# A change to a kernel

A Trainium2 kernel in raw Bass. Each change is traced through the code before it is run; then its result is given, and at the end why.

## The inputs

From the reference program:

~~~python
D_MODEL = 1024
BATCH = 1
SEQ = 1024
DEPTH = 1
RET_HEADS = 4
RET_QK_DIM = D_MODEL // RET_HEADS
RET_V_DIM = 2 * RET_QK_DIM
RET_QK_WIDTH = RET_HEADS * RET_QK_DIM
RET_V_WIDTH = RET_HEADS * RET_V_DIM
RET_CHUNK = 128
ROPE_BASE = 10000.0
LRU_WIDTH = D_MODEL
LRU_BLOCK = 256
LRU_BLOCKS = LRU_WIDTH // LRU_BLOCK
LRU_CONV = 4
LRU_C = 8.0
FFN_HIDDEN = ((8 * D_MODEL // 3 + 255) // 256) * 256
FFN_CONV = 3
NORM_EPS = 1e-6
GN_EPS = 1e-5
IN_SIZES = (RET_QK_WIDTH, RET_QK_WIDTH, RET_V_WIDTH, RET_V_WIDTH, LRU_WIDTH, LRU_WIDTH, D_MODEL, D_MODEL)
IN_WIDTH = sum(IN_SIZES)
SPLIT_POINTS = [int(v) for v in np.cumsum(IN_SIZES)[:-1]]
kernel_name = "hybrid_retention_rglru_convffn"
_drawn_inputs = setup_inputs
def setup_inputs(seed: int = 0) -> dict:
    key = jax.random.key(seed)
    ks = jax.random.split(key, 24)
    f = jnp.float32
    def nrm(k, shape, scale):
        return jax.random.normal(k, shape, f) * scale
    u = jax.random.uniform(ks[12], (DEPTH, LRU_WIDTH), f, 0.9, 0.999)
    a0 = u ** (1.0 / LRU_C)
    return {
        "x": nrm(ks[0], (BATCH, SEQ, D_MODEL), 1.0),
        "in_norm_g": 1.0 + nrm(ks[1], (DEPTH, D_MODEL), 0.02),
        "w_in": nrm(ks[2], (DEPTH, D_MODEL, IN_WIDTH), D_MODEL ** -0.5),
        "ret_gn_g": 1.0 + nrm(ks[3], (DEPTH, RET_V_WIDTH), 0.02),
        "w_ret_o": nrm(ks[4], (DEPTH, RET_V_WIDTH, D_MODEL), RET_V_WIDTH ** -0.5),
        "lru_conv_w": nrm(ks[5], (DEPTH, LRU_CONV, LRU_WIDTH), LRU_CONV ** -0.5),
        "lru_conv_b": nrm(ks[6], (DEPTH, LRU_WIDTH), 0.02),
        "lru_w_a": nrm(ks[7], (DEPTH, LRU_BLOCKS, LRU_BLOCK, LRU_BLOCK), LRU_BLOCK ** -0.5),
        "lru_b_a": nrm(ks[8], (DEPTH, LRU_BLOCKS, LRU_BLOCK), 0.02),
        "lru_w_i": nrm(ks[9], (DEPTH, LRU_BLOCKS, LRU_BLOCK, LRU_BLOCK), LRU_BLOCK ** -0.5),
        "lru_b_i": nrm(ks[10], (DEPTH, LRU_BLOCKS, LRU_BLOCK), 0.02),
        "lru_a_param": jnp.log(a0) - jnp.log1p(-a0),
        "w_rnn_o": nrm(ks[13], (DEPTH, LRU_WIDTH, D_MODEL), LRU_WIDTH ** -0.5),
        "w_out": nrm(ks[14], (DEPTH, D_MODEL, D_MODEL), D_MODEL ** -0.5),
        "ffn_norm_g": 1.0 + nrm(ks[15], (DEPTH, D_MODEL), 0.02),
        "w_up": nrm(ks[16], (DEPTH, D_MODEL, 2 * FFN_HIDDEN), D_MODEL ** -0.5),
        "ffn_conv_w": nrm(ks[17], (DEPTH, FFN_CONV, 2 * FFN_HIDDEN), FFN_CONV ** -0.5),
        "ffn_conv_b": nrm(ks[18], (DEPTH, 2 * FFN_HIDDEN), 0.02),
        "w_down": nrm(ks[19], (DEPTH, FFN_HIDDEN, D_MODEL), FFN_HIDDEN ** -0.5),
        "final_norm_g": 1.0 + nrm(ks[20], (D_MODEL,), 0.02),
    }
def setup_inputs(seed=0):
    import zlib
    import numpy as np
    out = dict(_drawn_inputs(seed))
    spreads = {}
    factors = {'in_norm_g': 3.117,
     'ret_gn_g': 8.0,
     'lru_b_a': 54.286,
     'lru_b_i': 40.632,
     'ffn_norm_g': 11.371,
     'ffn_conv_b': 11.302,
     'final_norm_g': 8.7,
     'lru_conv_b': 3.65}
    for name, (base, spread) in spreads.items():
        noise = np.random.default_rng([zlib.crc32(name.encode()), seed]).standard_normal(out[name].shape)
        drawn = base * np.exp(spread * noise) if base else spread * noise
        out[name] = __import__('jax').numpy.asarray(drawn.astype(out[name].dtype))
    for name, factor in factors.items():
        out[name] = (out[name] * factor).astype(out[name].dtype)
    return out
~~~

## The kernel

This version passes the check below. Parts that the changes do not touch are left out, as marked.

~~~python
import concourse.bass as bass
from concourse import mybir
F32 = mybir.dt.float32
F32R = mybir.dt.float32r
ALU = mybir.AluOpType
ACT = mybir.ActivationFunctionType
P = 128
D = 1024
S = 1024
KT = D // P
HALF = 512
HEADS = 4
# ... lines 13 to 25 left out
D_W = ["b11", "t4", "t2", "t1", "t3", "b22", "b21"]
# ... lines 27 to 35 left out
IN_BLOCKS = 28
W_T, W_L, W_P, W_U, W_C = IN_BLOCKS, 4 * IN_BLOCKS + 1, 7 * IN_BLOCKS, 4 * IN_BLOCKS, 4 * IN_BLOCKS
# ... lines 38 to 40 left out
HI, LO = 0, 1
# ... lines 42 to 54 left out
O_W = ["b11", "b21", "t2", "t1", "b22", "t3", "t4"]
# ... lines 56 to 91 left out
def build(nc, a):
# ... lines 93 to 181 left out
    A11, A12, A22, S2, S1, S3, S4 = 0, 6, 4, 2, 5, 1, 3
    s3f, e = at("s3f", [P, 4, HALF], F32, A + 48 * K1)
    s1f, _ = at("s1f", [P, 4, HALF], F32, e)
    a22f, e = at("a22f", [P, 4, HALF], F32, R0)
    fst, _ = at("fst", [P, 2, 2, 4 + S], F32, e)
    t4x, _ = at("t4x", [P, 2, 4, P], F32R, e)
# ... lines 188 to 194 left out
    U_P1, U_U1, U_P5, U_U2 = 0, 1, 2, 3
# ... lines 196 to 220 left out
    names = """alone const_in cs_in xt0 xt1 xt2 xt3 xt4 xt5 xt6 xt7 raw0 raw1 whi0 whi1 wsp0 wsp1 blk0 blk1 ini
        wa_in wa_hi wa_lo xt1_in xt1_f rb rb_ps
        ss_done std_done rs_done xn_done tr_ps nhi_done nsp_done
# ... lines 224 to 228 left out
        mx_in0 mx_in1 mx_in2 mx_in3 mx_mul mx_f o_ps o_s x_re q_st q_hi o_act x1_done x1_st x1_st2 x1_st3
          a22_in xs_hi xs_lo  s2_f s1_f
        fraw0 fraw1 f_t13 f_t2 f_t4 f_hi f_lo f_pr f_u f_c tap0 tap1 conv_done g_silu a_mul h_st2
        dwr0 dwr1 dw_hi dw_lo dh_hi dh_lo d_b d_ps d_add tq_in tq_st tq_out
         """.split()
    sem = {n: nc.alloc_semaphore(n) for n in names}
    fraw, dwr = ([sem[n + "0"], sem[n + "1"]] for n in ("fraw", "dwr"))
# ... lines 236 to 247 left out
 "whole": ("wa_lo", 1), "neg_in": ("rb_ps", 1), "a12_in": ("rb", 4), "a11_in": ("q_hi", 4), "s4_f": ("nsp_done", 16), "s3_f": ("nhi_done", 16), "out_t": ("sp_st", 2), "out_done": ("const_in", 32)}
# ... lines 249 to 265 left out
    def split_hi(act, pair, slot, n=BE):
        act.wait_ge(raw_in[slot], pair * 32 + 32)
        act.wait_ge(blk[slot], pair + 1)
        act.activation(ws[:, slot, HI, 0:n], raw[:, slot, 0:n], ACT.Copy).then_inc(w_hi[slot], 1)
# ... lines 270 to 280 left out
        pe.matmul(out, w(HI), x(HI), start=first, stop=False, skip_group_check=True)
        pe.matmul(out, w(HI), x(LO), start=False, stop=False, skip_group_check=True)
        return pe.matmul(out, w(LO), x(HI), start=False, stop=last, skip_group_check=True)
    def feature_jobs(pe, slot, src, bank0, before, done, around=None, late_first=False):
# ... lines 285 to 308 left out
    PRODUCTS = [(E_B11, A11), (E_B21, A12), (E_T4, A22), (E_T2, S2), (E_T1, S1), (E_T3, S3), (E_B22, S4)]
# ... lines 310 to 313 left out
    IN_PREP = {"b1": 1, "t4": 2, "t2": 3, "t13": 4, "b22": 5}
# ... lines 315 to 324 left out
    PREP = {(0, "b1"): 1, (1, "b1"): 2, (0, "t4"): 3, (0, "t2"): 4, (1, "t4"): 5, (0, "t13"): 6, (1, "t2"): 7,
            (0, "b22"): 8, (1, "t1"): 9, (1, "t3"): 10, (1, "b22"): 11}
    STEADY = {"b1": 1, "t4": 2, "t13": 3, "t2": 4, "b22": 4}
# ... lines 328 to 332 left out
    COPIES = {(0, U_P1): 1, (0, U_U1): 2, (1, U_P1): 3, (0, U_P5): 4, (0, U_U2): 5, (1, U_P5): 6, (1, U_U1): 7, (1, U_U2): 8}
# ... lines 334 to 361 left out
    def raw_view(u):
        return raw[:, u, :].rearrange("p (k c) -> p k c", k=KT)
    def raw_half(u, cols):
        return raw_view(u)[:, :, cols].rearrange("p (h k) c -> p h k c", h=2)
    M0, M1 = slice(0, P), slice(P, 2 * P)
# ... lines 367 to 410 left out
    with block:
        @block.sync
        def _(sp_):
# ... lines 414 to 430 left out
            sp_.wait_ge(sem["xn_done"], 4)
# ... lines 432 to 586 left out
            def reto_w(i):
# ... lines 588 to 593 left out
                if name[0] == "t":
                    src = scr_q[{"t3": 0, "t1": 1, "t2": 2, "t4": 3}[name], k.start * P:k.stop * P, :]
# ... lines 596 to 647 left out
            def out_w(i):
# ... lines 649 to 653 left out
                if name[0] == "t":
                    src = scr_o[{"t3": 0, "t1": 1, "t2": 2, "t4": 3}[name], k.start * P:k.stop * P, :]
# ... lines 656 to 660 left out
            def load_up(b, u, quarters=range(2)):
                v = w_up.rearrange("(k p) n -> p k n", p=P)
                for q in quarters:
                    sp_.dma_start(raw_view(u)[:, 4 * q:4 * q + 4, :], v[:, 4 * q:4 * q + 4, ds(up_column(b, u), BC)]
                                  ).then_inc(fraw[u], 16)
# ... lines 666 to 710 left out
            def down_w(i):
# ... lines 712 to 717 left out
                if name[0] == "t":
                    src = scr_t[{"t3": 0, "t1": 1, "t2": 2, "t4": 3}[name], k0 * P:(k0 + n) * P, :]
# ... lines 720 to 752 left out
            sp_.wait_ge(sem["x1_st3"], 16)
# ... lines 754 to 784 left out
        def _(pool):
# ... lines 786 to 886 left out
            for j in range(4):
                pool.wait_ge(sem["x1_done"], x1_count(2 * j + 1))
                pool.dma_start(x1_rows[:, 2 * j:2 * j + 2, :], x1[:, 2 * j:2 * j + 2, :]).then_inc(
                    sem[("x1_st", "x1_st", "x1_st2", "x1_st3")[j]], 16)
# ... lines 891 to 895 left out
        def _(pe):
# ... lines 897 to 899 left out
            for t in range(4):
                pe.wait_ge(sem["xn_done"], t + 1)
# ... lines 902 to 925 left out
            def in_product(b, q, u):
# ... lines 927 to 936 left out
                elif q == 2:
                    pe.wait_ge(sem["f_lo"], in_prepared(b, "t4"))
# ... lines 939 to 945 left out
                elif q == 4:
                    if early and b == 0:
                        pe.wait_ge(sem["q_st"], 7)
                    pe.wait_ge(sem["f_lo"], in_prepared(b, "t13"))
# ... lines 950 to 1162 left out
            pe.wait_ge(sem["xn_done"], 8)
# ... lines 1164 to 1181 left out
            def block_waits(b, q, u):
# ... lines 1183 to 1189 left out
                elif q == 2:
                    pe.wait_ge(sem["f_lo"], prepared(b, "t4") + W_L)
                    if not (isinstance(b, int) and b < 2):
                        pe.wait_ge(sem["f_c"], b * 4 - 5 + W_C)
                elif q == 3:
                    pe.wait_ge(sem["f_lo"], prepared(b, "t2") + W_L)
                    pe.wait_ge(sem["f_u"], copied(b, U_P1) + W_U)
                elif q == 4:
                    pe.wait_ge(sem["f_lo"], prepared(b, "t1" if isinstance(b, int) and b == 1 else "t13") + W_L)
# ... lines 1199 to 1218 left out
            pe.wait_ge(sem["xn_done"], 12)
# ... lines 1220 to 1233 left out
            part(1, 2, 1, w=t4x)
# ... lines 1235 to 1274 left out
        def _(act):
# ... lines 1276 to 1286 left out
            def turned_hi(k):
                act.wait_ge(sem["tr_ps"], k + 1)
                act.activation(ax(HI, k, 0), ps[:, k, :], ACT.Copy,
                               scale=prm[:, PRM["in_g"] + k:PRM["in_g"] + k + 1]).then_inc(sem["nhi_done"], 1)
            def late_hi(k):
                act.wait_ge(sem["xt1_f"], k + 1)
                act.activation(ax(HI, k, 1), xt1[:, k, :], ACT.Copy).then_inc(sem["nhi_done"], 1)
# ... lines 1294 to 1296 left out
            act.activation(ws[:, 0, HI, 0:BE // 2], raw[:, 0, 0:BE // 2], ACT.Copy).then_inc(sem["wa_hi"], 1)
# ... lines 1298 to 1302 left out
            act.activation(ws[:, 0, HI, BE // 2:], raw[:, 0, BE // 2:], ACT.Copy).then_inc(w_hi[0], 1)
# ... lines 1304 to 1324 left out
            def prep_hi(b, u, group):
                if group == "b1":
                    src, dst = raw_half(u, M0), wx[:, E_B11:E_B21 + 1, HI, :, :]
                elif group == "t4":
                    src, dst = raw_view(u)[:, 4:8, M0], wx[:, E_T4, HI, :, :]
                elif group == "t13":
# ... lines 1331 to 1337 left out
                elif group == "t2":
                    src, dst = raw_view(u)[:, 0:4, M1], wx[:, E_T2, HI, :, :]
                else:
                    src, dst = raw_view(u)[:, 4:8, M1], wx[:, E_B22, HI, :, :]
                act.activation(dst, src, ACT.Copy).then_inc(sem["f_hi"], 1)
            def comb_hi(dst, src, step):
                act.wait_ge(sem["q_st"], step)
                act.activation(dst, src[:, :, :], ACT.Copy).then_inc(sem["q_hi"], 1)
# ... lines 1346 to 1358 left out
            act.wait_ge(sem["f_t4"], 1)
            prep_hi(0, 0, "t4")
# ... lines 1361 to 1365 left out
            prep_hi(0, 0, "t13")
            def in_copy(b, u, which):
# ... lines 1368 to 1371 left out
                act.activation(ub[:, which, :], ps[:, 4 * u + BANKS[q], :], ACT.Copy).then_inc(sem["f_u"], 1)
            IN_FUNC = {"g": ACT.Silu, "m": ACT.Sigmoid, "gr": ACT.Gelu_apprx_tanh}
            def in_out(b):
# ... lines 1375 to 1380 left out
                if kind == "g":
                    for m in range(2):
                        act.wait_ge(sem["o_act"], ACTED[b] + m + 1)
                        c = PRM["gn_g"] + (IN_COL[b] - COL_G) // P + m
                        act.activation(ost[:, u, m, :], ost[:, u, m, :], ACT.Copy, scale=prm[:, c:c + 1]).then_inc(
# ... lines 1386 to 1389 left out
            in_copy(0, 0, U_P1)
            comb_hi(sc4[:, LO, :, :], caf, 7)
            prep_hi(0, 0, "b22")
            for b in range(IN_BLOCKS):
                u, more = b % 2, b + 1 < IN_BLOCKS
                early = b == 0 or IN_KIND[b - 1] == "xr"
                if b:
# ... lines 1397 to 1400 left out
                    in_copy(b, u, U_P1)
                if more:
# ... lines 1403 to 1408 left out
                    act.wait_ge(sem["f_t4"], b + 2)
                    act.wait_ge(sem["f_pr"], produced(b, 2, True))
                    prep_hi(b + 1, 1 - u, "t4")
# ... lines 1412 to 1420 left out
                if more:
                    act.wait_ge(sem["f_t13"], b + 2)
                    act.wait_ge(sem["f_pr"], produced(b, 5, True))
                    prep_hi(b + 1, 1 - u, "t13")
            def evac_v(i, half, tiles):
                n = i - V_PAIRS[0]
                for t in tiles:
# ... lines 1428 to 1431 left out
                    act.activation(ost[:, half, t // 2, (t % 2) * HALF:(t % 2 + 1) * HALF], ps[:, t, :], ACT.Copy,
# ... lines 1433 to 1438 left out
            for n in range(LRU_BLOCKS):
# ... lines 1440 to 1450 left out
                act.activation(gws[:, HI, :], graw[:, :], ACT.Copy).then_inc(sem["gw_hi"], 1)
# ... lines 1452 to 1454 left out
                act.activation(xcs[:, HI, :, :], xc[:, u, :, :], ACT.Copy).then_inc(sem["x_hi"], 1)
# ... lines 1456 to 1481 left out
            def yr_hi(t):
                act.wait_ge(sem[f"ys_in{t % 2}"], 16 * (t // 2 + 1))
                alone(act)
                act.activation(yr[:, :, HI, t, :], stg[:, t % 2, :].rearrange("p (h c) -> p h c", h=2), ACT.Copy).then_inc(sem["ys_hi"], 1)
# ... lines 1486 to 1499 left out
            def qk_hi(r):
# ... lines 1501 to 1504 left out
                act.activation(qkvs[:, slot, HI, QK_COLS], qkv[:, slot, QK_COLS], ACT.Copy).then_inc(sem["qhi"], 1)
            def v_hi(r):
                slot = r % 2
                act.activation(qkvs[:, slot, HI, V_COLS], qkv[:, slot, V_COLS], ACT.Copy).then_inc(sem["vhi"], 1)
# ... lines 1509 to 1520 left out
            def first_b1_hi(b):
                act.wait_ge(fraw[b], 32)
                act.activation(bx[:, b, :, HI, :, :], raw_half(b, M0), ACT.Copy).then_inc(sem["f_hi"], 1)
            def reto_w_hi(i):
# ... lines 1525 to 1530 left out
                act.activation(wsr[u][:, HI, :, :], out_raw(i), ACT.Copy).then_inc(late_sem("rw_hi"), 1)
            R_LOADS = {0: "y11", 1: "y22", 6: "y12"}
            R_FROM = {2: (1, "s2"), 3: (0, "s1"), 4: (2, "s3"), 5: (1, "s4")}
            def reto_y_hi(i):
# ... lines 1535 to 1542 left out
                act.activation(ysr[u][:, HI, :, :], yq[q][:, k, :], ACT.Copy).then_inc(late_sem("ry_hi"), 1)
# ... lines 1544 to 1550 left out
            for r in range(32):
# ... lines 1552 to 1554 left out
                act.activation(ktm[:, slot, HI, :], ps[:, 1, 0:QK], ACT.Copy).then_inc(sem["km_hi"], 1)
                act.wait_ge(sem["sc_mk"], r + 1)
                act.activation(scs[:, slot, HI, :], sc[:, slot, :], ACT.Copy).then_inc(sem["sc_hi"], 1)
                if 1 <= r < 31:
                    qk_hi(r + 1)
                if r:
                    deviation(r - 1)
                if 1 <= r < 31:
                    v_hi(r + 1)
                if r:
                    normalise(r - 1)
                if j < 7:
                    act.wait_ge(sem["t_done"], h * 7 + j + 1)
                    act.activation(state_s[:, slot, HI, :, :], state[:, :, :], ACT.Copy).then_inc(sem["s_hi"], 1)
                if j == 3 and h < 3:
                    pair, s_ = rnno_pair(h + 1)
                    act.wait_ge(raw_in[s_], pair * 32 + 32)
                    act.wait_ge(blk[s_], pair + 1)
                    act.activation(ws[:, s_, HI, 0:BE // 2], raw[:, s_, 0:BE // 2], ACT.Copy).then_inc(late_sem("w_hi_a"), 1)
                if j == 5 and h < 3:
                    pair, s_ = rnno_pair(h + 1)
                    act.activation(ws[:, s_, HI, BE // 2:], raw[:, s_, BE // 2:], ACT.Copy).then_inc(w_hi[s_], 1)
                if r == 29:
                    reto_w_hi(0)
                if r == 31:
                    reto_y_hi(0)
            reto_w_hi(1)
            reto_y_hi(1)
            deviation(31)
            normalise(31)
            def reto_copy(p):
                half, n = ((1, 0), (0, 0), (1, 1), (0, 1))[p]
                act.wait_ge(*late_count("r_b", 4 * p + 4))
                for q in range(2):
                    act.activation(yacc[:, 4 * n + 2 * q:4 * n + 2 * q + 2, half * HALF:(half + 1) * HALF],
                                   ps[:, D_BANK[p] + 2 * q:D_BANK[p] + 2 * q + 2, :], ACT.Copy).then_inc(sem["r_cp"], 1)
            def out_y_hi(i):
                p, c, k = out_at(i)
                u = i % 2
                act.wait_ge(*((sem["mx_f"], 2 * c + 2), (sem["mx_f"], 6 + 2 * c), (sem["o_s"], 2 * c + 2), (sem["o_s"], c + 5),
                              (sem["o_s"], c + 7), (sem["o_s"], 2 * c + 1), (sem["mx_f"], 10 + 2 * c))[p])
                act.activation(ysr[u][:, HI, :, :], mq[:, O_FORM[p], k, :], ACT.Copy).then_inc(late_sem("ry_hi"), 1)
            for i in range(2, R_CHUNKS):
                reto_w_hi(i)
                reto_y_hi(i)
                if i in (5, 9, 13, 17):
                    reto_copy(i // 4 - 1)
            def norm2(t):
                act.wait_ge(sem["x1_done"], x1_count(t))
                norm_scale_act(act, x1, t, sem["ss_done"], sem["std_done"], xn1, KT)
            for i in range(R_CHUNKS, R_CHUNKS + O_CHUNKS):
                reto_w_hi(i)
                out_y_hi(i)
                if i == R_CHUNKS + 9:
                    first_b1_hi(0)
                elif i == R_CHUNKS + 10:
                    first_b1_hi(1)
                if i == R_CHUNKS + 11:
                    norm2(0)
                    norm2(1)
                elif i == R_CHUNKS + 12:
                    norm2(2)
                    norm2(3)
            half_of = [None]
            gcol = [prm[:, PRM["ffn_g"] + k:PRM["ffn_g"] + k + 1] for k in range(KT)]
            def turned(n):
                act.wait_ge(sem["tr_ps"], 8 + n)
            def s_hi(slot, src, ready):
                for c in range(2):
                    ready(c)
                    act.activation(xs[:, slot, HI, 2 * c:2 * c + 2, :], src[:, 2 * c:2 * c + 2, :], ACT.Copy).then_inc(
                        sem["xs_hi"], 1)
            for k in range(4):
                turned(k + 1)
                act.activation(a11f[:, k, :], ps[:, k, :], ACT.Copy, scale=gcol[k]).then_inc(late_sem("a11_in"), 1)
            s_hi(A11, a11f, lambda c: act.wait_ge(*late_count("a11_in", 2 * c + 2)))
            norm2(4)
            for k in range(4):
                turned(4 + k + 1)
                act.activation(a12f[:, k, :], ps[:, k, :], ACT.Copy, scale=gcol[4 + k]).then_inc(late_sem("a12_in"), 1)
            norm2(5)
            act.wait_ge(sem["x1_st"], 32)
            s_hi(A12, a12f, lambda c: act.wait_ge(*late_count("a12_in", 2 * c + 2)))
            for t in range(6, 8):
                norm2(t)
# ... lines 1640 to 1645 stand in the diff
                act.wait_ge(sem["f_pr"], produced(b, q) + W_P)
                if isinstance(b, int) and b == 1:
                    if which == U_U1:
                        dst = u1x
                        act.wait_ge(sem["xs_lo"], 14)
                    else:
                        act.wait_ge(sem["f_c"], {U_P1: 1, U_P5: 2, U_U2: 3}[which] + W_C)
# ... lines 1653 to 1667 stand in the diff
            s_hi(S1, s1f, lambda c: act.wait_ge(sem["s1_f"], c + 1))
            s_hi(S3, s3f, lambda c: act.wait_ge(*late_count("s3_f", 2 * c + 2)))
            copy_u(0, 0, U_U1)
            prep_hi(1, 1, "t2")
            copy_u(1, 1, U_P1)
            copy_u(0, 0, U_P5)
            prep_hi(0, 0, "b22")
            prep_hi(1, 1, "t1")
            act.wait_ge(sem["xs_lo"], 12)
            s_hi(S4, a12f, lambda c: act.wait_ge(*late_count("s4_f", c + 1)))
            copy_u(0, 0, U_U2)
            prep_hi(1, 1, "t3")
            copy_u(1, 1, U_P5)
            copy_u(1, 1, U_U1)
            act.wait_ge(sem["f_pr"], produced(0, 6) + W_P)
            prep_hi(1, 1, "b22")
            def conv_first(b, u):
                for m in range(2):
                    act.wait_ge(sem["f_c"], b * 4 + (3 + m) + W_C)
                    if u == 0:
                        if not (isinstance(b, int) and b == 0):
                            act.wait_ge(sem["a_mul"], b // 2 if isinstance(b, int) else half_of[0])
                    elif not (isinstance(b, int) and b == 1):
                        act.wait_ge(sem["h_st2"], (b - 1) * 8)
                    c = (b + m) if u == 0 else (b + (21 + m))
                    act.activation((vt if u else gt)[:, m, :], fst[:, u, m, 4:], ACT.Identity,
                                   scale=prm[:, ds(c * 3 + (2 + PRM["fconv_w"]), 1)],
                                   bias=prm[:, ds(c + PRM["fconv_b"], 1)]).then_inc(sem["tap0"], 1)
            def silu_gate(b):
                for m in range(2):
                    act.wait_ge(sem["conv_done"], b * 2 + (m + 1))
                    act.activation(gt[:, m, :], gt[:, m, :], ACT.Silu).then_inc(sem["g_silu"], 1)
            def next_b1_hi(b, u):
                act.wait_ge(fraw[1 - u], (b + 1 if u else b) * 16 + 32)
                act.wait_ge(sem["f_pr"], produced(b, 1) + W_P)
                prep_hi(b + 1, 1 - u, "b1")
            def next_t4_hi(b, u):
                act.wait_ge(sem["f_t4"], b + 2 + W_T)
                act.wait_ge(sem["f_pr"], produced(b, 2) + W_P)
                prep_hi(b + 1, 1 - u, "t4")
            def next_t13_hi(b, u):
                act.wait_ge(sem["f_t13"], b + 2 + W_T)
                act.wait_ge(sem["f_pr"], produced(b, 5) + W_P)
                prep_hi(b + 1, 1 - u, "t13")
            conv_first(0, 0)
            next_b1_hi(1, 1)
            copy_u(1, 1, U_U2)
            next_t4_hi(1, 1)
            next_t13_hi(1, 1)
            def steady(b, u, more=True):
                second = isinstance(b, int) and b == 2
                act.wait_ge(sem["f_t2"], b + 1 + W_T)
                act.wait_ge(sem["f_pr"], produced(b - 1, 6) + W_P)
                prep_hi(b, u, "t2b22")
                if second:
                    copy_u(b, u, U_P1)
                conv_first(b - 1, 1 - u)
                if not second:
                    copy_u(b, u, U_P1)
                if second:
                    next_b1_hi(b, u)
                    copy_u(b, u, U_U1)
                    copy_u(b, u, U_P5)
                    next_t4_hi(b, u)
                    silu_gate(0)
                else:
                    if more:
                        next_b1_hi(b, u)
                        next_t4_hi(b, u)
                    else:
                        down_w_hi(0)
                    copy_u(b, u, U_U1)
                    copy_u(b, u, U_P5)
                    if not more:
                        down_h_hi(0)
                    if u:
                        silu_gate(b - 1)
                copy_u(b, u, U_U2)
                if more:
                    next_t13_hi(b, u)
            def down_w_hi(i):
# ... lines 1749 to 1755 left out
                act.activation(wsd[u][:, HI, 0:n, :], raw[:, u, 0:n * HALF].rearrange("p (k c) -> p k c", k=n), ACT.Copy
# ... lines 1757 to 1761 left out
            def down_h_hi(i):
# ... lines 1763 to 1775 left out
                act.activation(hsd[u][:, HI, 0:n, :], hq[q][:, k0:k0 + n, :], ACT.Copy).then_inc(sem["dh_hi"], 1)
# ... lines 1777 to 1805 left out
        def _(dve):
# ... lines 1807 to 1822 left out
            for t in range(4):
                norm_apply_dve(dve, x_in, xn_in, t, sem["std_done"], sem["rs_done"], sem["xn_done"])
# ... lines 1825 to 1838 left out
                dve.reciprocal(rms_rs[:, t:t + 1], rms_rs[:, t:t + 1]).then_inc(sem["rs_done"], 1)
                dve.wait_ge(sem["rs_done"], t + 1)
# ... lines 1841 to 1866 left out
            def combine_t13(b, u, loaded=None):
                r = raw_view(u)
                if loaded:
                    dve.wait_ge(*loaded)
                else:
                    dve.wait_ge(fraw[u], (b - u) * 16 + 32)
                dve.tensor_tensor(tt[u][:, :, :, :], raw_half(u, M1), r[:, 0:4, :].rearrange("p k (m c) -> p m k c", m=2),
                                  ALU.subtract).then_inc(sem["f_t13"], 1)
            def combine_t2(b, u, w_t=W_T):
                r = raw_view(u)
                dve.wait_ge(sem["f_t13"], b + 1 + w_t)
                dve.tensor_tensor(r[:, 0:4, M1], r[:, 4:8, M1], tt[u][:, 0, :, :], ALU.subtract).then_inc(sem["f_t2"], 1)
            def combine_t4(b, u, w_t=W_T, lo=None):
                r = raw_view(u)
                dve.wait_ge(sem["f_t2"], b + 1 + w_t)
                dve.wait_ge(sem["f_lo"], lo if lo else prepared(b, "b1") + W_L)
                dve.tensor_tensor(r[:, 4:8, M0], r[:, 4:8, M0], r[:, 0:4, M1], ALU.subtract).then_inc(sem["f_t4"], 1)
            def prep_lo(b, u, group, hi_count=None):
                first = isinstance(b, int) and b < 2 and hi_count is None
                dve.wait_ge(sem["f_hi"], hi_count if hi_count else prepared(b, "t2" if group == "t2b22" else group) + W_L)
                if group == "b1":
                    src, dst, hi = raw_half(u, M0), wx[:, E_B11:E_B21 + 1, LO, :, :], wx[:, E_B11:E_B21 + 1, HI, :, :]
                elif group == "t4" and first and b == 1:
                    src, dst, hi = raw_view(u)[:, 4:8, M0], t4x[:, LO, :, :], t4x[:, HI, :, :]
                elif group == "t4":
                    src, dst, hi = raw_view(u)[:, 4:8, M0], wx[:, E_T4, LO, :, :], wx[:, E_T4, HI, :, :]
                elif group == "t13":
                    src, dst, hi = tt[u][:, :, :, :], wx[:, E_T1:E_T3 + 1, LO, :, :], wx[:, E_T1:E_T3 + 1, HI, :, :]
                elif group == "t1":
                    src, dst, hi = tt[u][:, 0, :, :], wx[:, E_T1, LO, :, :], wx[:, E_T1, HI, :, :]
                elif group == "t3":
                    src, dst, hi = tt[u][:, 1, :, :], wx[:, E_T3, LO, :, :], wx[:, E_T3, HI, :, :]
                elif group == "t2b22":
                    src, dst, hi = raw_half(u, M1), wx[:, E_T2:E_B22 + 1, LO, :, :], wx[:, E_T2:E_B22 + 1, HI, :, :]
                elif group == "t2":
                    src, dst, hi = raw_view(u)[:, 0:4, M1], wx[:, E_T2, LO, :, :], wx[:, E_T2, HI, :, :]
                else:
                    src, dst, hi = raw_view(u)[:, 4:8, M1], wx[:, E_B22, LO, :, :], wx[:, E_B22, HI, :, :]
                dve.tensor_tensor(dst, src, hi.bitcast(F32), ALU.subtract).then_inc(sem["f_lo"], 1)
# ... lines 1906 to 1943 left out
            combine_t13(0, 0, (raw_in[0], IN_PAIRS[0] * 32 + 32))
# ... lines 1945 to 1951 left out
            prep_lo(0, 0, "b1", 1)
            combine_t4(0, 0, 0, 1)
# ... lines 1954 to 1956 left out
            prep_lo(0, 0, "t4", 2)
            prep_lo(0, 0, "t2", 3)
            step_done(6)
            comb_lo(sc1[:, LO, :, :], cbf, sc1[:, HI, :, :], 3)
            prep_lo(0, 0, "t13", 4)
            comb_lo(sc4[:, HI, :, :], caf, sc4[:, LO, :, :], 4)
            prep_lo(0, 0, "b22", 5)
# ... lines 1964 to 1967 left out
            def in_c(b, u, n):
                pair, kind = in_pair(b)[0], IN_KIND[b]
                if n == 0:
# ... lines 1971 to 1977 left out
                    m, half, x, y = 0, 0, ps[:, 4 * u + 1, :], ub[:, U_P1, :]
# ... lines 1979 to 1995 left out
            for b in range(IN_BLOCKS):
                u, more, before = b % 2, b + 1 < IN_BLOCKS, IN_KIND[b - 1] if b else None
                if b:
                    prep_lo(b, u, "t2b22", in_prepared(b, "t2"))
                if more:
                    pair, slot = in_pair(b + 1)
                    combine_t13(b + 1, 1 - u, (raw_in[slot], pair * 32 + 32))
# ... lines 2003 to 2008 left out
                if more:
                    prep_lo(b + 1, 1 - u, "b1", in_prepared(b + 1, "b1"))
                    combine_t4(b + 1, 1 - u, 0, in_prepared(b + 1, "b1"))
                    prep_lo(b + 1, 1 - u, "t4", in_prepared(b + 1, "t4"))
# ... lines 2013 to 2022 left out
                if more:
                    prep_lo(b + 1, 1 - u, "t13", in_prepared(b + 1, "t13"))
# ... lines 2025 to 2127 left out
            def first_b1_lo(b):
                dve.wait_ge(sem["f_hi"], prepared(b, "b1") + W_L)
                dve.tensor_tensor(bx[:, b, :, LO, :, :], raw_half(b, M0), bx[:, b, :, HI, :, :].bitcast(F32),
# ... lines 2131 to 2232 left out
            def reto_last(t):
                dve.wait_ge(*late_count("r_ps", t + 1))
                dve.tensor_tensor(yacc[:, t, HALF:], yacc[:, t, HALF:], ps[:, t, :], ALU.add).then_inc(sem["acc"], 1)
            def out_y_lo(i):
                p, c, k = out_at(i)
                u = i % 2
                dve.wait_ge(*late_count("ry_hi", i + 1))
                dve.tensor_tensor(ysr[u][:, LO, :, :], mq[:, O_FORM[p], k, :], ysr[u][:, HI, :, :].bitcast(F32),
                                  ALU.subtract).then_inc(late_sem("ry_lo"), 1)
            def out_lo(i):
                reto_w_lo(i)
                out_y_lo(i)
            def out_s3(c):
                k = slice(2 * c, 2 * c + 2)
                dve.wait_ge(sem["mx_f"], 14 + 2 * c)
                dve.wait_ge(*late_count("ry_lo", R_CHUNKS + c + 1))
                dve.tensor_tensor(mq[:, Q_A11, k, :], mq[:, Q_A11, k, :], mq[:, Q_A21, k, :], ALU.subtract).then_inc(sem["o_s"], 1)
            def out_s2(c):
                k = slice(2 * c, 2 * c + 2)
                dve.wait_ge(sem["o_s"], 2 * c + 1)
                dve.tensor_tensor(mq[:, Q_S2, k, :], mq[:, Q_A22, k, :], mq[:, Q_A11, k, :], ALU.subtract).then_inc(sem["o_s"], 1)
            def out_s1(c):
                k = slice(2 * c, 2 * c + 2)
                dve.wait_ge(sem["o_s"], 2 * c + 2)
                dve.tensor_tensor(mq[:, Q_A21, k, :], mq[:, Q_A21, k, :], mq[:, Q_A22, k, :], ALU.add).then_inc(sem["o_s"], 1)
            def out_s4(c):
                k = slice(2 * c, 2 * c + 2)
                dve.wait_ge(sem["o_s"], 2 * c + 2)
                dve.wait_ge(*late_count("ry_lo", R_CHUNKS + 2 + c + 1))
                dve.tensor_tensor(mq[:, Q_A12, k, :], mq[:, Q_A12, k, :], mq[:, Q_S2, k, :], ALU.subtract).then_inc(sem["o_s"], 1)
            def out_add(p, half, n, q):
                dve.wait_ge(sem["o_ps"], 4 * p + 2 * q + 2)
                dve.wait_ge(sem["x_re"], 16 * half + 16)
                t, bank, cols = 4 * half + 2 * q, O_BANK[p] + 2 * q, slice(n * HALF, (n + 1) * HALF)
                dve.tensor_tensor(x1[:, t:t + 2, cols], x1[:, t:t + 2, cols], ps[:, bank:bank + 2, :], ALU.add
                                  ).then_inc(sem["x1_done"], 1)
            def out_last(t):
                p = len(O_W) - 1
                dve.wait_ge(sem["o_ps"], 4 * p + t + 1)
                dve.tensor_tensor(x1[:, 4 + t, 0:HALF], x1[:, 4 + t, 0:HALF], ps[:, O_BANK[p] + t, :], ALU.add
                                  ).then_inc(sem["x1_done"], 1)
            def norm2(t):
                norm_apply_dve(dve, x1, xn1, t, sem["std_done"], sem["rs_done"], sem["xn_done"], KT)
            def s_lo(slot, src, c, count):
                dve.wait_ge(sem["xs_hi"], count)
                k = slice(2 * c, 2 * c + 2)
                dve.tensor_tensor(xs[:, slot, LO, k, :], src[:, k, :], xs[:, slot, HI, k, :].bitcast(F32),
                                  ALU.subtract).then_inc(sem["xs_lo"], 1)
            i = R_CHUNKS
            out_lo(i)
            mixed(10)
            mixed(11)
            for t in range(4):
                reto_last(t)
            out_lo(i + 1)
            for n in range(12, 16):
                mixed(n)
            out_lo(i + 2)
            out_s3(0)
            out_s2(0)
            out_lo(i + 3)
            out_s3(1)
            out_s2(1)
            out_add(0, 0, 0, 0)
            out_lo(i + 4)
            out_add(0, 0, 0, 1)
            out_lo(i + 5)
            out_s1(0)
            out_s1(1)
            out_lo(i + 6)
            out_add(1, 0, 0, 0)
            out_add(1, 0, 0, 1)
            out_lo(i + 7)
            out_s4(0)
            out_add(2, 0, 1, 0)
            out_add(2, 0, 1, 1)
            out_s4(1)
            out_lo(i + 8)
            out_add(3, 1, 1, 0)
            out_add(3, 1, 1, 1)
# ... lines 2313 to 2319 stand in the diff
            out_add(4, 0, 1, 0)
            out_add(4, 0, 1, 1)
            out_lo(i + 11)
            first_b1_lo(0)
            norm2(0)
            norm2(1)
            out_lo(i + 12)
            out_add(5, 1, 1, 0)
            out_add(5, 1, 1, 1)
            norm2(2)
            norm2(3)
            out_lo(i + 13)
            first_b1_lo(1)
            combine_t4(0, 0)
            s_lo(A11, a11f, 0, 1)
            out_last(0)
            s_lo(A11, a11f, 1, 2)
            out_last(1)
# ... lines 2338 to 2353 stand in the diff
                dve.scalar_tensor_tensor(out=s3f[:, k, :], in0=ps[:, (5, 2, 3, 6)[k], :], scalar=neg_g[:, k:k + 1],
                                         in1=a11f[:, k, :], op0=ALU.mult, op1=ALU.add).then_inc(late_sem("s3_f"), 1)
            def combine_s2(c):
                k = slice(2 * c, 2 * c + 2)
                dve.wait_ge(*late_count("s3_f", 2 * c + 2))
                dve.wait_ge(sem["xs_lo"], 5 + c)
                dve.tensor_tensor(a22f[:, k, :], a22f[:, k, :], s3f[:, k, :], ALU.subtract).then_inc(sem["s2_f"], 1)
            for k in range(4):
                combine_s3(k)
# ... lines 2363 to 2378 stand in the diff
            def add_c11(b, u):
                dve.wait_ge(sem["f_pr"], produced(b, 1) + W_P)
                dve.wait_ge(sem["f_u"], copied(b, U_P1) + W_U)
                dve.tensor_tensor(fst[:, u, 0, 4:4 + HALF], ps[:, 4 * u + 1, :], ub[:, U_P1, :], ALU.add).then_inc(sem["f_c"], 1)
            def add_c22_c21(b, u):
                dve.wait_ge(sem["f_u"], copied(b, U_U2) + W_U)
                dve.tensor_tensor(fst[:, u, 1, 4 + HALF:], ub[:, U_U2, :], ub[:, U_P5, :], ALU.add).then_inc(sem["f_c"], 1)
                dve.tensor_tensor(fst[:, u, 0, 4 + HALF:], ps[:, 4 * u + 3, :], ub[:, U_U2, :], ALU.add).then_inc(sem["f_c"], 1)
            def add_c12(b, u):
                dve.wait_ge(sem["f_pr"], produced(b, 6) + W_P)
                dve.tensor_tensor(fst[:, u, 1, 4:4 + HALF], ps[:, 4 * u + 2, :],
                                  u1x if isinstance(b, int) and b == 1 else ub[:, U_U1, :], ALU.add).then_inc(sem["f_c"], 1)
            def conv_tap(b, u, m, q):
                dst, src = (vt if u else gt)[:, m, :], fst[:, u, m, 4 - q:4 - q + S]
                c = (b + m) if u == 0 else (b + (21 + m))
                if q == 1:
                    dve.wait_ge(sem["tap0"], b * 2 + (m + 1))
                else:
                    dve.wait_ge(sem["tap1"], b * 2 + (m + 1))
                dve.scalar_tensor_tensor(out=dst, in0=src, scalar=prm[:, ds(c * 3 + (2 - q + PRM["fconv_w"]), 1)],
                                         in1=dst, op0=ALU.mult, op1=ALU.add).then_inc(
                    sem["tap1" if q == 1 else "conv_done"], 1)
            def multiply(g):
                dve.wait_ge(sem["g_silu"], g * 2 + 2)
                dve.wait_ge(sem["conv_done"], g * 4 + 4)
                dve.tensor_tensor(vt[:, :, :], vt[:, :, :], gt[:, :, :], ALU.mult).then_inc(sem["a_mul"], 1)
            s_lo(S1, s1f, 1, 10)
            add_c11(0, 0)
            prep_lo(1, 1, "t2")
            s_lo(S3, s3f, 0, 11)
            s_lo(S3, s3f, 1, 12)
            for c in range(2):
                k = slice(2 * c, 2 * c + 2)
                dve.tensor_tensor(a12f[:, k, :], a12f[:, k, :], a22f[:, k, :], ALU.subtract).then_inc(late_sem("s4_f"), 1)
            prep_lo(0, 0, "b22")
            prep_lo(1, 1, "t1")
            s_lo(S4, a12f, 0, 13)
            s_lo(S4, a12f, 1, 14)
            add_c22_c21(0, 0)
            prep_lo(1, 1, "t3")
            add_c12(0, 0)
            prep_lo(1, 1, "b22")
            def body(b, u, more=True):
                v = 1 - u
                if more:
                    combine_t13(b + 1, v)
                    combine_t2(b + 1, v)
                conv_tap(b - 1, v, 0, 1)
                add_c11(b, u)
                if more:
                    prep_lo(b + 1, v, "b1")
                    combine_t4(b + 1, v)
                conv_tap(b - 1, v, 0, 2)
                if more:
                    prep_lo(b + 1, v, "t4")
                else:
                    down_w_lo(0)
                conv_tap(b - 1, v, 1, 1)
                conv_tap(b - 1, v, 1, 2)
            def ending(b, u, more=True):
                if not more:
                    down_h_lo(0)
                add_c22_c21(b, u)
                if more:
                    prep_lo(b + 1, 1 - u, "t13")
                add_c12(b, u)
            def steady(g, u, more=True):
                b = g * 2 + u
                prep_lo(b, u, "t2b22")
                body(b, u, more)
                if u == 0:
                    multiply(g - 1)
                ending(b, u, more)
            def down_w_lo(i):
                p, c, k0, n = down_at(i)
                u = i % 2
                dve.wait_ge(sem["dw_hi"], i + 1)
                dve.tensor_tensor(wsd[u][:, LO, 0:n, :], raw[:, u, 0:n * HALF].rearrange("p (k c) -> p k c", k=n),
                                  wsd[u][:, HI, 0:n, :].bitcast(F32), ALU.subtract).then_inc(sem["dw_lo"], 1)
            def down_h_lo(i):
# ... lines 2459 to 2463 left out
            combine_t13(2, 0)
            combine_t2(2, 0)
            prep_lo(2, 0, "b1")
            combine_t4(2, 0)
            conv_tap(0, 0, 0, 1)
            add_c11(1, 1)
            prep_lo(2, 0, "t4")
            add_c22_c21(1, 1)
            conv_tap(0, 0, 0, 2)
            prep_lo(2, 0, "t13")
            add_c12(1, 1)
            prep_lo(2, 0, "t2b22")
# ... lines 2476 to 2512 left out
                dve.reciprocal(rms_rs[:, t:t + 1], rms_rs[:, t:t + 1]).then_inc(sem["rs_done"], 1)
                dve.wait_ge(sem["rs_done"], 2 * KT + n + 1)
# ... lines 2515 to 2622 left out
~~~

## The check

Each version is built for the chip and then run in the instruction-level simulator with its race detector on. The run must end, and the outputs must be finite and agree with the reference within bounds. A version can fail by a data race, a semaphore race, a deadlock, NaN or inf, wrong values, a read of memory that it has not written, or a refusal by the build. The simulator fills memory that was never written with NaN and refuses most reads of bytes that still belong to an earlier tile. The race detector takes semaphore waits and drains, with what follows from them, as order. Queue order serves between TensorE's matmuls and transposes, except in the row-tile case below; on another engine it does not order a compute instruction's write after an earlier compute instruction's read, whatever the distance. It also counts as data races, when nothing orders them, two engines on one PSUM bank and 32-partition quadrant, reads included; two matmuls from different row tiles of one tiling mode into one bank and quadrant; and two Pool instructions in which different Q7 cores both read or both write the same 16 partitions, the cores being counted from each operand's start partition. A wait on an engine's compute instruction covers its earlier compute instructions. Most reads of SBUF or PSUM bytes last written under another tensor's name are refused, padding included.

## Change 1, to the kernel above

~~~diff
--- before.py
+++ after.py
@@ -1640,6 +1640,9 @@
             act.wait_ge(sem["f_t4"], 1 + W_T)
             prep_hi(0, 0, "t4")
             prep_hi(0, 0, "t2")
+            act.wait_ge(sem["f_t4"], 2 + W_T)
+            act.wait_ge(sem["x1_st3"], 16)
+            act.activation(t4x[:, HI, :, :], raw_view(1)[:, 4:8, M0], ACT.Copy).then_inc(sem["f_hi"], 1)
             def copy_u(b, u, which):
                 q = (0, 3, 4, 5)[which]
                 dst = ub[:, which, :]
@@ -1653,15 +1656,12 @@
                 elif which < 2 and not (isinstance(b, int) and b == 0):
                     act.wait_ge(sem["f_c"], b * 4 - (3 if which == 0 else 0) + W_C)
                 act.activation(dst, ps[:, 4 * u + BANKS[q], :], ACT.Copy).then_inc(sem["f_u"], 1)
-            copy_u(0, 0, U_P1)
             act.wait_ge(sem["x1_st2"], 16)
             for k in range(4):
                 turned(8 + k + 1)
                 act.activation(a22f[:, k, :], ps[:, (2, 3, 6, 7)[k], :], ACT.Copy, scale=gcol[4 + k]).then_inc(sem["a22_in"], 1)
             s_hi(A22, a22f, lambda c: act.wait_ge(sem["a22_in"], 2 * c + 2))
-            act.wait_ge(sem["f_t4"], 2 + W_T)
-            act.wait_ge(sem["x1_st3"], 16)
-            act.activation(t4x[:, HI, :, :], raw_view(1)[:, 4:8, M0], ACT.Copy).then_inc(sem["f_hi"], 1)
+            copy_u(0, 0, U_P1)
             prep_hi(0, 0, "t13")
             s_hi(S2, a22f, lambda c: act.wait_ge(sem["s2_f"], c + 1))
             act.wait_ge(sem["f_pr"], produced(1, 1) + W_P)
@@ -2313,7 +2313,6 @@
             out_lo(i + 9)
             dve.tensor_scalar(neg_g[:, :], prm[:, PRM["ffn_g"]:PRM["ffn_g"] + KT], -1.0, None, ALU.mult).then_inc(
                 late_sem("neg_in"), 1)
-            dve.wait_ge(fraw[0], 32)
             combine_t13(0, 0)
             combine_t2(0, 0)
             out_lo(i + 10)
@@ -2338,16 +2337,17 @@
             norm2(4)
             out_last(2)
             out_last(3)
+            combine_t13(1, 1)
             norm2(5)
-            combine_t13(1, 1)
             combine_t2(1, 1)
+            combine_t4(1, 1)
             s_lo(A12, a12f, 0, 3)
             s_lo(A12, a12f, 1, 4)
             for t in range(6, 8):
                 norm2(t)
             prep_lo(0, 0, "t4")
             prep_lo(0, 0, "t2")
-            combine_t4(1, 1)
+            prep_lo(1, 1, "t4")
             dve.wait_ge(*late_count("neg_in", 1))
             def combine_s3(k):
                 dve.wait_ge(sem["tr_ps"], 20 + k + 1)
@@ -2363,16 +2363,17 @@
             s_lo(A22, a22f, 0, 5)
             s_lo(A22, a22f, 1, 6)
             combine_s2(0)
-            prep_lo(1, 1, "t4")
             combine_s2(1)
-            s_lo(S2, a22f, 0, 7)
-            s_lo(S2, a22f, 1, 8)
-            prep_lo(0, 0, "t13")
-            for c in range(2):
+            def combine_s1(c):
                 k = slice(2 * c, 2 * c + 2)
                 dve.wait_ge(sem["s2_f"], c + 1)
                 dve.tensor_tensor(s1f[:, k, :], a11f[:, k, :], a22f[:, k, :], ALU.add).then_inc(sem["s1_f"], 1)
+            s_lo(S2, a22f, 0, 7)
+            combine_s1(0)
+            s_lo(S2, a22f, 1, 8)
+            prep_lo(0, 0, "t13")
             s_lo(S1, s1f, 0, 9)
+            combine_s1(1)
             dve.wait_ge(sem["s1_f"], 2)
             dve.wait_ge(sem["f_pr"], produced(1, 2) + W_P)
             dve.memset(fst[:, :, :, 0:4], 0.0)
~~~

### Trace

1. The diff, in order.
   - ACT: the `t4x[:, HI]` copy, with its waits on `f_t4` ≥ 2+W_T and `x1_st3` ≥ 16, moves up to follow `prep_hi(0, 0, "t2")`.
   - ACT: `copy_u(0, 0, U_P1)` moves behind the a22f evacuation and `s_hi(A22, ...)`.
   - DVE: a `fraw[0]` wait is dropped.
   - DVE: `combine_t13(1, 1)` moves ahead of `norm2(5)`. `combine_t4(1, 1)` moves ahead of `norm2(6)` and `norm2(7)`. `prep_lo(1, 1, "t4")` moves ahead of `combine_s3`.
   - DVE: the S1 sums become `combine_s1(c)`, placed among the S2 and S1 splits.

2. Is the dropped `fraw[0]` wait needed? `combine_t13(0, 0)` itself runs `dve.wait_ge(fraw[u], (b - u) * 16 + 32)`, which is 32 for b=u=0. It closes there. For (1, 1) it is also 32.

3. Do the shared counts keep their meaning?
   - PREP gives (0,t4)=3, (0,t2)=4, (1,t4)=5, (0,t13)=6.
   - The new ACT order is t4, t2, t4x, t13, so `f_hi` moves 3, 4, 5, 6 above its base.
   - The new DVE order of `prep_lo` is the same, so `f_lo` agrees.
   - `copy_u(0, 0, U_P1)` is still the first copy, and COPIES gives it 1.

4. Can the early `combine_t4(1, 1)` start? It waits on `f_t2` ≥ 2+W_T, posted by the `combine_t2(1, 1)` just before it, and on `f_lo` ≥ 2+W_L, posted by `first_b1_lo(1)` earlier in DVE order. That `f_lo` wait also follows ACT's `first_b1_hi(1)`, so the raw half M0 has been read before it is rewritten. There is no hang and no race on raw.

5. Does moving `copy_u` close a cycle? PE's q=3 needs `f_u` ≥ `copied(0, U_P1)` = 1. ACT now posts it after the a22 evacuation, which needs `turned(9)` to `turned(12)`. PRODUCTS puts A22 at q=2, ahead of q=3, so block 0's fourth product already needs A22. No cycle shows in the printed lines; PE's exact order is left out.

6. S1 chain. `combine_s1(0)` needs `s2_f` 1, and `combine_s2` runs earlier. ACT's `s_hi(S1)` trip c=0 needs `s1_f` 1 and posts `xs_hi` 9. `s_lo(S1, s1f, 0, 9)` meets it, then `combine_s1(1)` posts 2 and trip c=1 proceeds to 10. The counts close. What lies under s1f beforehand is left out.

7. What must precede the ACT write to `t4x`?
   - `a22f` starts at R0 and takes 4·512·4 = 8 KiB; `t4x` starts at its end `e` and takes 2·4·128·4 = 4 KiB per partition.
   - The guards are `x1_st2` for a22f and `x1_st3` for t4x. In the Pool loop these are the stores of x1 rows 4-5 and rows 6-7, and each pair of rows is 8 KiB. So the guards place a22f on rows 4-5 and t4x on row 6. The address of x1 is left out, but a store of rows 6-7 has no other reason to hold t4x back.
   - Postponing the `x1_st2` wait is harmless under that layout.

8. A store is not the only reader of x1 row 6. DVE runs `norm_apply_dve(dve, x1, xn1, t, ...)` for t=6. Does anything now order that read before the t4x write?
   - Before the change there were two closures. `combine_t4(1, 1)` stood after `norm2(6)` and `norm2(7)` on DVE, so `f_t4` ≥ 2+W_T covered them. ACT had also passed `turned(9)` to `turned(12)`, the transposes for A22, which take rows 4-7 of xn1.
   - After it, DVE runs `combine_t4(1, 1)`, both A12 `s_lo`, then `norm2(6)`. `f_t4` reaches 2+W_T before that read is issued.

9. Do the other ACT waits help?
   - `x1_st3` follows `x1_done` at `x1_count(7)`, reached by the `out_last` additions, also ahead of `norm2(6)`.
   - `f_t4` ≥ 1+W_T is older still.
   - The printed `prep_hi` branches for t4 and t2 show no wait.
   - ACT's own `norm2(6)` passes `ss_done` and `std_done` to its helper; DVE waits on `std_done` for the apply, which is the opposite direction. The helper's body is left out, but its arguments include neither `rs_done` nor `xn_done`.
   - `turned(9)` now comes after the write.

10. So ACT can finish `norm2(7)`, two weight copies and then write t4x while DVE has not yet read x1 row 6. The Trainium skill states that engines have separate instruction streams and synchronise only through semaphores. ACT write against DVE read of the same SBUF bytes has no covering wait. Wrong normalised rows could follow, but the race detector meets the missing order first.

11. Weighing: counts, splits and the S1 chain hold. The `t4x` write lost both covers for the DVE read in `norm2(6)`. It rests on the overlap of t4x with x1 that the `x1_st3` guard implies. The forecast is a data race in SBUF between ACT's `t4x[:, HI, :, :]` write and DVE's read of x1.

Verdict before the run: it fails with a data race (chance of passing: 12 in 100).

### Result

The version failed with a data race.

~~~text
RaceCondition: Single-core race (core 0)
READ(x1_107) without proper synchronization with prior op WRITE(t4x_122) which is Activation instruction #800, but this READ is only synchronized with Activation instructions through #795.
Prior Instruction I-9985 : ACT Activation wait:S[x1_st3]>=16 out=[dt.float32r@t4x_122_set:[[1024, 128], [1, 512]]] in=[dt.float32@raw_58_set+3072:[[4096, 128], [256, 4], [1, 128]], 0, 1, 0] func=ActivationFunctionType.Copy  update:S[f_hi]++1
Current Instruction I-13219 : DVE TensorScalarPtr wait:S[rs_done]>=15 out=[dt.float32@xn1_108_set+6144:[[8192, 128], [1, 1024]]] in=[dt.float32@x1_107_set+6144:[[8192, 128], [1, 1024]], dt.float32@rms_rs_54_set+6:[[8, 128], [1, 1]]] op0=AluOpType.mult reverse0=False op1=AluOpType.bypass reverse1=False apply_transpose=False is_tensor_scalar_addr=False is_scalar_tensor_tensor=False is_tensor_tensor_scan=False negate_second_output=False  update:S[xn_done]++1
~~~

## Trying a fix

Steps 8 and 10 found it: ACT #800, I-9985, writes `t4x`, while I-13219, `norm2(6)` (`rs_done` ≥ 15), reads x1 at element 6144, row 6, synchronized only through #795. The early `combine_t4(1, 1)` exposed it. ACT must wait for that read, so `xn_done` ≥ 15.

~~~diff
--- before.py
+++ after.py
@@ -1643,4 +1643,5 @@
             act.wait_ge(sem["f_t4"], 2 + W_T)
             act.wait_ge(sem["x1_st3"], 16)
+            act.wait_ge(sem["xn_done"], KT + 7)
             act.activation(t4x[:, HI, :, :], raw_view(1)[:, 4:8, M0], ACT.Copy).then_inc(sem["f_hi"], 1)
             def copy_u(b, u, which):
~~~

The count KT + 7 names `norm2(6)`, so its DVE read, and through `std_done` ACT's own norm read, precede the write. ACT has already issued `norm2(6)` and posted `xs_hi` 3 and 4, so no cycle appears. `prep_lo(1, 1, "t4")` inherits the order through `f_hi`. The moved `copy_u` and the earlier `combine_s1(0)` rest on left-out PE waits and the layout under s1f, and could hide a second fault; passing is still likelier. Chance of passing: 80 in 100.

The patched version deadlocked.

~~~text
DeadlockException: Deadlock detected!
simulate(): machine quiescent with 42 timeline(s) still parked — deadlock:
  core 0 I-1082: parked on SemWait { wait: SyncWait { sync_type: semaphore, id: 234, ant_name: Some("f_lo"), wait_mode: sem_ge_imm, wait_value: Some(121), wait_reg: None }, receive_overhead_ns: 0 }
  core 0 I-13230: parked on SemWait { wait: SyncWait { sync_type: semaphore, id: 233, ant_name: Some("f_hi"), wait_mode: sem_ge_imm, wait_value: Some(118), wait_reg: None }, receive_overhead_ns: 7 }
  core 0 I-13232: parked on DeviceAcquire { device: Engine { engine: DVE, component: WAIT_STAGE }, role: OTHER, parts: DeviceParts { mask: 65535, mode: 0 } }
  core 0 I-13940: parked on SemWait { wait: SyncWait { sync_type: semaphore, id: 242, ant_name: Some("a_mul"), wait_mode: sem_ge_reg, wait_value: None, wait_reg: Some("Pool_tmp_1810") }, receive_overhead_ns: 8 }
[cut]
~~~

### A second try, on top of the first

The cause named in the first try stands; its patch miscounted. DVE's I-13230 waits `f_hi` ≥ 118, W_L + 5 = 113 + 5, which only the `t4x` copy posts, so ACT has not passed its waits. DVE is already at `prep_lo(1, 1, "t4")`, behind `norm2(7)`. The printed first norm posts `xn_done` only in `for t in range(4)`; the other four tiles likely post elsewhere, as `rs_done` does. SP waits for 4, and PE for 8 and 12. `norm2(0)` to `norm2(7)` therefore post 5 to 12, `norm2(6)` posts 11, and `xn_done` ≥ KT + 7 = 15 never comes. The base of eight fits `rs_done` ≥ 15, not `xn_done`. The repair needs 11. I-1082 waits `f_lo` ≥ 121, a later consequence; the message is cut.

~~~diff
--- before.py
+++ after.py
@@ -1643,5 +1643,5 @@
             act.wait_ge(sem["f_t4"], 2 + W_T)
             act.wait_ge(sem["x1_st3"], 16)
-            act.wait_ge(sem["xn_done"], KT + 7)
+            act.wait_ge(sem["xn_done"], 4 + 7)
             act.activation(t4x[:, HI, :, :], raw_view(1)[:, 4:8, M0], ACT.Copy).then_inc(sem["f_hi"], 1)
             def copy_u(b, u, which):
~~~

With four posts before `norm2(0)`, 11 is exactly `norm2(6)`, the read of x1 row 6, and it is reachable: its DVE side needs only `xs_hi` and `std_done` counts that ACT has posted earlier. Both the race and the deadlock should close. A count below 11 would leave the race. What remains is a fault hidden behind them, in the moved `copy_u` or the earlier s1f sums, whose surroundings are left out. Chance of passing: 84 in 100.

The patched version passed the check.

The pass confirms that 11 is reachable and orders the `t4x` write after the DVE read of x1 row 6; it was not run on a chip. It cures the fault; in return the copy, and the ACT work behind it, wait until DVE has finished `norm2(6)`. That `norm2(6)` posts 11 is inferred, since some posts of `xn_done` may stand in left-out lines; PE's waits for 8 and 12 and the two runs agree with it. "The count KT + 7 names `norm2(6)`" was false: that count, a guess at left-out lines, is 15, while `norm2(6)` posts 11. The first try also named only the early `combine_t4(1, 1)`: the fault needed the copy's move ahead of `turned(9)` to `turned(12)` as well, since either cover alone would have ordered the read before the write. No hunk was tested alone.

## Why change 1 failed

A wait on an engine's compute instruction covers its earlier compute instructions, by the check's rule. Before the change, `combine_t4(1, 1)` followed `norm2(6)` on DVE, so ACT's `f_t4` wait covered that read, and `turned(9)` to `turned(12)` stood ahead of the copy.

A chip would have the same hazard. The Trainium skill's architecture page says that engines run in parallel and synchronise only through semaphores, so row 6 could be overwritten before it is normalised (not run).

The trace in hindsight. The forecast was right, by the true cause. Step 8 decided it: it asked who else reads x1 row 6 and saw that `f_t4` is now posted before `norm2(6)`. Step 7's placement of t4x on row 6 was inferred from the `x1_st3` guard, because the address of x1 was left out; the message bears it out. Step 9 rested on the left-out helper body, and step 5 on the left-out order of PE. The message supports step 9, as it finds the pair unsynchronised. The deadlock came from the first try's count, not from the change: the patched version's pass supports the absence of a hang in steps 4 and 5.

To carry over. When a signalling instruction moves earlier on its engine, list which earlier instructions the waits on it used to cover. For a buffer that overlays another, check every reader of the old bytes, since a wait on the store covers a compute engine's read only where the store is itself ordered after that read. Take the count of a new wait from that semaphore's own posts, not from a neighbouring semaphore's base.
